# Row kurtosis reworked: split-row tiles, means through TensorE, batched final statistics and a hand-ordered schedule

A Trainium2 kernel in Tile, reviewed for correctness before it was run.

## The reference

~~~python
import numpy as np
def setup_inputs():
    rows, cols = 1024, 8192
    return {"x": np.random.randn(rows, cols).astype(np.float32)}
def reference(x: np.ndarray) -> np.ndarray:
    mean = np.mean(x, axis=-1, keepdims=True)
    std = np.std(x, axis=-1, keepdims=True)
    z = (x - mean) / (std + 1e-8)
    return (np.mean(z ** 4, axis=-1) - 3).astype(np.float32)
import numpy as _np_drawn
_drawn = setup_inputs
def setup_inputs():
    _np_drawn.random.seed(19975280)
    return _drawn()
~~~

## The kernel before

This version passed the check below.

~~~python
from contextlib import ExitStack
import concourse.bass as bass
import concourse.tile as tile
from concourse import bass_utils, mybir
from concourse._compat import with_exitstack
@with_exitstack
def kernel_body(
    ctx: ExitStack,
    tc: tile.TileContext,
    x: bass.AP,
    out: bass.AP,
):
    nc = tc.nc
    f32 = mybir.dt.float32
    f16 = mybir.dt.float16
    AO = mybir.AluOpType
    AF = mybir.ActivationFunctionType
    n_rows, n_cols = x.shape
    P = 128
    assert n_rows % P == 0
    n_tiles = n_rows // P
    inv_n = 1.0 / float(n_cols)
    neg_inv_n = -inv_n
    n_f = float(n_cols)
    NBUF = 5
    big = ctx.enter_context(tc.tile_pool(name="big", bufs=NBUF))
    dummy = ctx.enter_context(tc.tile_pool(name="dummy", bufs=1))
    small = ctx.enter_context(tc.tile_pool(name="small", bufs=1))
    scalpool = ctx.enter_context(tc.tile_pool(name="scalpool", bufs=n_tiles))
    C_R = 2304
    C_L = n_cols - C_R
    pending = []
    allS = []
    for it in range(n_tiles):
        r0 = it * P
        xf = big.tile([P, n_cols], f32)
        nc.sync.dma_start(out=xf, in_=x[r0:r0 + P, :])
        xh = xf.bitcast(f16)
        T2 = xh[:, :n_cols]
        T1 = xh[:, n_cols:2 * n_cols]
        s2 = scalpool.tile([P, 1], f32)
        s4a = scalpool.tile([P, 1], f32)
        s4b = scalpool.tile([P, 1], f32)
        neg_mu = scalpool.tile([P, 1], f32)
        allS.append((s2, s4a, s4b, neg_mu))
        dummyA = dummy.tile([P, n_cols], f16)
        with tc.high_priority():
            nc.vector.tensor_scalar(
                out=dummyA, in0=xf, scalar1=neg_inv_n, scalar2=0.0,
                op0=AO.mult, op1=AO.add, accum_out=neg_mu,
            )
        nc.scalar.activation(
            out=T2, in_=xf, func=AF.Square, bias=neg_mu, accum_out=s2,
        )
        pending.append((T1, T2, s4a, s4b))
        if len(pending) > 2:
            pT1, pT2, ps4a, ps4b = pending.pop(0)
            nc.scalar.activation(
                out=pT1[:, :C_L], in_=pT2[:, :C_L], func=AF.Square, accum_out=ps4a,
            )
            nc.vector.tensor_tensor_reduce(
                out=pT1[:, C_L:], in0=pT2[:, C_L:], in1=pT2[:, C_L:], scale=1.0, scalar=0.0,
                op0=AO.mult, op1=AO.add, accum_out=ps4b,
            )
    for (pT1, pT2, ps4a, ps4b) in pending:
        nc.scalar.activation(
            out=pT1[:, :C_L], in_=pT2[:, :C_L], func=AF.Square, accum_out=ps4a,
        )
        nc.vector.tensor_tensor_reduce(
            out=pT1[:, C_L:], in0=pT2[:, C_L:], in1=pT2[:, C_L:], scale=1.0, scalar=0.0,
            op0=AO.mult, op1=AO.add, accum_out=ps4b,
        )
    krt = small.tile([P, n_tiles], f32)
    for it, (s2, s4a, s4b, neg_mu) in enumerate(allS):
        s4t = small.tile([P, 1], f32)
        nc.gpsimd.tensor_tensor(out=s4t, in0=s4a, in1=s4b, op=AO.add)
        iv = small.tile([P, 1], f32)
        nc.vector.reciprocal(iv, s2)
        iv2 = small.tile([P, 1], f32)
        nc.gpsimd.tensor_tensor(out=iv2, in0=iv, in1=iv, op=AO.mult)
        k = krt[:, it:it + 1]
        nc.gpsimd.tensor_tensor(out=k, in0=s4t, in1=iv2, op=AO.mult)
        nc.gpsimd.tensor_scalar(
            out=k, in0=k, scalar1=n_f, scalar2=-3.0, op0=AO.mult, op1=AO.add,
        )
    for it in range(n_tiles):
        nc.sync.dma_start(out=out[it * P:(it + 1) * P], in_=krt[:, it])
_INS = ['x']
_OUTS = [((1024,), 'float32')]
def kernel(**inputs):
    import numpy as _np
    import concourse.bacc as _bacc
    import concourse.tile as _tile
    from concourse import mybir as _mybir
    from concourse.bass_utils import run_bass_kernel_spmd as _run
    nc = _bacc.Bacc("TRN2", target_bir_lowering=False, num_devices=1)
    arrays, args = {}, []
    for name in _INS:
        a = _np.ascontiguousarray(inputs[name])
        if a.dtype.kind in "iu":
            a = a.astype(_np.int64)
        arrays[f"in_{name}_dram"] = a
        args.append(nc.dram_tensor(f"in_{name}_dram", a.shape, _mybir.dt.from_np(a.dtype), kind="ExternalInput").ap())
    for i, (shape, dtype) in enumerate(_OUTS):
        dt = _mybir.dt.from_np(_np.dtype(dtype))
        args.append(nc.dram_tensor(f"out_{i}_dram", shape, dt, kind="ExternalOutput").ap())
    with _tile.TileContext(nc) as tc:
        kernel_body(tc, *args)
    r = _run(nc, [arrays], core_ids=[0])
    got = tuple(r.results[0][f"out_{i}_dram"] for i in range(len(_OUTS)))
    return got[0]
~~~

## The change

The rewrite puts two half-rows of each of 64 rows on the 128 partitions, giving sixteen [128, 4096] tiles that stream through twelve SBUF slots. TensorE takes over the row sums with accumulated fp32 transposes. This leaves ScalarE and VectorE to share the squaring and fourth-power passes. Per-partition moments are collected in three batches and combined by selector matmuls. The order of work is written by hand so that the first batch retires inside the loop and the last group's tail stays short.

~~~diff
--- before.py
+++ after.py
@@ -2,90 +2,151 @@
 import concourse.bass as bass
 import concourse.tile as tile
 from concourse import bass_utils, mybir
 from concourse._compat import with_exitstack
+f32 = mybir.dt.float32
+bf16 = mybir.dt.bfloat16
+AO = mybir.AluOpType
+AF = mybir.ActivationFunctionType
+P = 128
+K = 2
+GROUPS = 16
+CHUNK = 1024
+SLOTS = 12
+ACT_S4 = 512
+LAST_ACT_S4 = 2304
+LAG_BATCH = 12
 @with_exitstack
 def kernel_body(
     ctx: ExitStack,
     tc: tile.TileContext,
     x: bass.AP,
     out: bass.AP,
 ):
     nc = tc.nc
-    f32 = mybir.dt.float32
-    f16 = mybir.dt.float16
-    AO = mybir.AluOpType
-    AF = mybir.ActivationFunctionType
     n_rows, n_cols = x.shape
-    P = 128
-    assert n_rows % P == 0
-    n_tiles = n_rows // P
-    inv_n = 1.0 / float(n_cols)
-    neg_inv_n = -inv_n
-    n_f = float(n_cols)
-    NBUF = 5
-    big = ctx.enter_context(tc.tile_pool(name="big", bufs=NBUF))
-    dummy = ctx.enter_context(tc.tile_pool(name="dummy", bufs=1))
-    small = ctx.enter_context(tc.tile_pool(name="small", bufs=1))
-    scalpool = ctx.enter_context(tc.tile_pool(name="scalpool", bufs=n_tiles))
-    C_R = 2304
-    C_L = n_cols - C_R
-    pending = []
-    allS = []
-    for it in range(n_tiles):
-        r0 = it * P
-        xf = big.tile([P, n_cols], f32)
-        nc.sync.dma_start(out=xf, in_=x[r0:r0 + P, :])
-        xh = xf.bitcast(f16)
-        T2 = xh[:, :n_cols]
-        T1 = xh[:, n_cols:2 * n_cols]
-        s2 = scalpool.tile([P, 1], f32)
-        s4a = scalpool.tile([P, 1], f32)
-        s4b = scalpool.tile([P, 1], f32)
-        neg_mu = scalpool.tile([P, 1], f32)
-        allS.append((s2, s4a, s4b, neg_mu))
-        dummyA = dummy.tile([P, n_cols], f16)
-        with tc.high_priority():
-            nc.vector.tensor_scalar(
-                out=dummyA, in0=xf, scalar1=neg_inv_n, scalar2=0.0,
-                op0=AO.mult, op1=AO.add, accum_out=neg_mu,
-            )
-        nc.scalar.activation(
-            out=T2, in_=xf, func=AF.Square, bias=neg_mu, accum_out=s2,
-        )
-        pending.append((T1, T2, s4a, s4b))
-        if len(pending) > 2:
-            pT1, pT2, ps4a, ps4b = pending.pop(0)
-            nc.scalar.activation(
-                out=pT1[:, :C_L], in_=pT2[:, :C_L], func=AF.Square, accum_out=ps4a,
-            )
-            nc.vector.tensor_tensor_reduce(
-                out=pT1[:, C_L:], in0=pT2[:, C_L:], in1=pT2[:, C_L:], scale=1.0, scalar=0.0,
-                op0=AO.mult, op1=AO.add, accum_out=ps4b,
-            )
-    for (pT1, pT2, ps4a, ps4b) in pending:
-        nc.scalar.activation(
-            out=pT1[:, :C_L], in_=pT2[:, :C_L], func=AF.Square, accum_out=ps4a,
-        )
+    R = P // K
+    W = n_cols // K
+    assert n_rows == GROUPS * R
+    neg_inv_n = -1.0 / float(n_cols)
+    AX = mybir.AxisListType.X
+    xpool = ctx.enter_context(tc.tile_pool(name="xpool", bufs=SLOTS))
+    const = ctx.enter_context(tc.tile_pool(name="const", bufs=1))
+    small = ctx.enter_context(tc.tile_pool(name="small", bufs=4))
+    fin = ctx.enter_context(tc.tile_pool(name="fin", bufs=1))
+    psum = ctx.enter_context(tc.tile_pool(name="psum", bufs=2, space=bass.MemoryType.PSUM))
+    psfin = ctx.enter_context(tc.tile_pool(name="psfin", bufs=1, space=bass.MemoryType.PSUM))
+    ctx.enter_context(tc.manual_schedule())
+    warm = const.tile([P, 1], f32, name="warm")
+    nc.vector.memset(warm, 0.0)
+    nc.scalar.activation(out=warm, in_=warm, func=AF.Square)
+    ident = const.tile([P, P], f32, name="ident")
+    nc.gpsimd.memset(ident, 1.0)
+    nc.gpsimd.affine_select(
+        out=ident, in_=ident, pattern=[[-1, P]], base=0,
+        channel_multiplier=1, compare_op=AO.is_equal, fill=0.0)
+    negcol = const.tile([P, 1], f32, name="negcol")
+    nc.gpsimd.memset(negcol, neg_inv_n)
+    sel = const.tile([P, R], f32, name="sel")
+    nc.gpsimd.memset(sel, neg_inv_n)
+    nc.gpsimd.affine_select(
+        out=sel, in_=sel, pattern=[[-K, R]], base=0,
+        channel_multiplier=1, compare_op=AO.is_ge, fill=0.0)
+    nc.gpsimd.affine_select(
+        out=sel, in_=sel, pattern=[[K, R]], base=K - 1,
+        channel_multiplier=-1, compare_op=AO.is_ge, fill=0.0)
+    one = const.tile([1, 1], f32, name="one")
+    nc.gpsimd.memset(one, 1.0)
+    batches = [list(range(LAG_BATCH)), list(range(LAG_BATCH, GROUPS - 1)), [GROUPS - 1]]
+    where = {}
+    for b in batches:
+        n = len(b)
+        sa = const.tile([P, 2 * n], f32, name=f"sa{b[0]}")
+        sd = const.tile([P, n], f32, name=f"sd{b[0]}")
+        for j, i in enumerate(b):
+            where[i] = (j, n, sa, sd)
+    xts = {}
+    tpss = {}
+    reds = {}
+    mpss = {}
+    def load(i):
+        xt = xpool.tile([P, W], f32, name="xt")
+        xts[i] = xt
+        src = x[i * R:(i + 1) * R, :].rearrange("r (k w) -> (r k) w", k=K)
+        for c in range(0, W, CHUNK):
+            nc.sync.dma_start(out=xt[:, c:c + CHUNK], in_=src[:, c:c + CHUNK])
+    def turn(i):
+        tps = psum.tile([P, P], f32, name="tps")
+        tpss[i] = tps
+        for c in range(0, W, P):
+            nc.tensor.matmul(tps, lhsT=xts[i][:, c:c + P], rhs=ident,
+                             start=c == 0, stop=c == W - P, is_transpose=True)
+    def reduce(i):
+        red = small.tile([P, P], f32, name="red")
+        reds[i] = red
+        nc.vector.tensor_reduce(
+            out=red.rearrange("p (r k) -> p r k", k=K),
+            in_=tpss[i].rearrange("p (r k) -> p r k", k=K).unsqueeze(2).to_broadcast([P, R, K, K]),
+            op=AO.add, axis=AX)
+    def mean(i):
+        mps = psum.tile([P, 1], f32, name="mps")
+        nc.tensor.matmul(mps, lhsT=reds[i], rhs=negcol, start=True, stop=True)
+        nmu = small.tile([P, 1], f32, name="nmu")
+        nc.scalar.copy(nmu, mps)
+        mpss[i] = nmu
+    def square(i):
+        j, n, sa, sd = where[i]
+        nc.scalar.activation(out=xts[i], in_=xts[i], func=AF.Square, bias=mpss[i],
+                             accum_out=sa[:, j:j + 1])
+    def fourth_act(i, c):
+        j, n, sa, sd = where[i]
+        nc.scalar.activation(out=xts[i][:, :c], in_=xts[i][:, :c], func=AF.Square,
+                             accum_out=sa[:, n + j:n + j + 1])
+    def fourth_dve(i, c):
+        j, n, sa, sd = where[i]
         nc.vector.tensor_tensor_reduce(
-            out=pT1[:, C_L:], in0=pT2[:, C_L:], in1=pT2[:, C_L:], scale=1.0, scalar=0.0,
-            op0=AO.mult, op1=AO.add, accum_out=ps4b,
-        )
-    krt = small.tile([P, n_tiles], f32)
-    for it, (s2, s4a, s4b, neg_mu) in enumerate(allS):
-        s4t = small.tile([P, 1], f32)
-        nc.gpsimd.tensor_tensor(out=s4t, in0=s4a, in1=s4b, op=AO.add)
-        iv = small.tile([P, 1], f32)
-        nc.vector.reciprocal(iv, s2)
-        iv2 = small.tile([P, 1], f32)
-        nc.gpsimd.tensor_tensor(out=iv2, in0=iv, in1=iv, op=AO.mult)
-        k = krt[:, it:it + 1]
-        nc.gpsimd.tensor_tensor(out=k, in0=s4t, in1=iv2, op=AO.mult)
-        nc.gpsimd.tensor_scalar(
-            out=k, in0=k, scalar1=n_f, scalar2=-3.0, op0=AO.mult, op1=AO.add,
-        )
-    for it in range(n_tiles):
-        nc.sync.dma_start(out=out[it * P:(it + 1) * P], in_=krt[:, it])
+            out=xts[i][:, c:], in0=xts[i][:, c:], in1=xts[i][:, c:], scale=1.0, scalar=0.0,
+            op0=AO.mult, op1=AO.add, accum_out=sd[:, j:j + 1])
+    def second_moment(b):
+        j, n, sa, sd = where[b[0]]
+        p2 = psfin.tile([n, R], f32, name="p2")
+        nc.tensor.matmul(p2, lhsT=sa[:, 0:n], rhs=sel, start=True, stop=True)
+        rec = fin.tile([n, R], f32, name="rec")
+        nc.vector.reciprocal(rec, p2)
+        rec2 = fin.tile([n, R], f32, name="rec2")
+        nc.vector.scalar_tensor_tensor(
+            out=rec2, in0=rec, scalar=-1.0, in1=rec, op0=AO.mult, op1=AO.mult)
+        return rec2
+    def finish(b, rec2):
+        j, n, sa, sd = where[b[0]]
+        p4 = psfin.tile([n, R], f32, name="p4")
+        nc.tensor.matmul(p4, lhsT=sa[:, n:2 * n], rhs=sel, start=True, stop=False)
+        nc.tensor.matmul(p4, lhsT=sd, rhs=sel, start=False, stop=True)
+        kr = fin.tile([n, R], f32, name="kr")
+        nc.vector.tensor_mul(kr, p4, rec2)
+        nc.vector.tensor_scalar_add(kr, kr, -3.0)
+        dst = out[b[0] * R:(b[0] + n) * R].rearrange("(g r) -> g r", r=R)
+        nc.sync.dma_start(out=dst, in_=kr)
+    L = GROUPS - 1
+    for i in range(GROUPS):
+        load(i)
+    for i in range(GROUPS):
+        turn(i)
+        reduce(i)
+        mean(i)
+        square(i)
+        if i >= 1:
+            fourth_dve(i - 1, ACT_S4)
+        if i < L:
+            fourth_act(i, ACT_S4)
+        if i == LAG_BATCH + 1:
+            finish(batches[0], second_moment(batches[0]))
+    rec2 = second_moment(batches[1])
+    rec2l = second_moment(batches[2])
+    fourth_act(L, LAST_ACT_S4)
+    fourth_dve(L, LAST_ACT_S4)
+    finish(batches[1], rec2)
+    finish(batches[2], rec2l)
 _INS = ['x']
 _OUTS = [((1024,), 'float32')]
 def kernel(**inputs):
     import numpy as _np
~~~

## The check

The check is the build for the chip, then a run in the instruction-level simulator with its race detector on. The run must end, and the outputs must be finite and agree with the reference within bounds. The ways it can end:

A. it passes
B. a data race: two accesses to the same memory (SBUF, PSUM or DRAM) that nothing orders, a PSUM bank conflict among them
C. a semaphore race: a wait that different increments can meet, or an increment or clear that is not ordered with a wait and can change what the wait sees
D. deadlock or hang: instructions wait on each other for ever, whether the build finds the cycle, the simulator stops, or the run times out
E. NaN or inf turns up in an output or on the way
F. wrong values: finite, but they differ from the reference by more than the check allows
G. a read of memory that was never written or still holds another tile's data, or an access out of bounds
H. the build refuses the kernel: no space, an operand or instruction that the hardware rules do not allow, or a check of the builder such as low-precision accumulation
I. the chip stops the program with an error

## The review, before the run

**Capacity.** `xpool` takes 12 × 16 KiB = 192 KiB per partition. `red` adds 2 KiB, and `ident`, `sel`, the `fin` tiles and the columns add roughly 2 KiB more. That is below the roughly 208 KiB which the Trainium skill's SBUF page calls usable. PSUM needs two banks each for `tps` and `mps` and one each for `p2` and `p4`, six of eight. No two of these tiles share a bank.

**Input slots.** All 16 loads are issued first on the sync queue. `load(12)` waits for tile 0, whose last use is `fourth_dve(0, ...)` at trip 1. `load(15)` waits for tile 3, released at trip 4. The first output DMA is issued at trip 13, behind loads that no longer depend on it. This closes if `manual_schedule()` fixes the order per engine. A strict order across all engines would already stop at `load(12)`.

**Loop dependencies.** The chain is `turn(i)` on PE, `reduce(i)` on DVE, the mean matmul on PE, then copy and `square(i)` on ACT. `fourth_dve(i-1)` follows `reduce(i)` and needs only `square(i-1)`. Two `tps` and `mps` buffers and four `red` and `nmu` buffers suffice. The two fourth-power pieces touch disjoint columns, `:c` and `c:`.

**Batch completeness.** The batches are groups 0–11, 12–14 and 15. Batch 0 finishes at trip 13, after `fourth_dve(11)` at trip 12. Group 14's DVE part runs at trip 15, and group 15's parts run before its `finish`. Every column of `sa` and `sd` is written before a matmul reads it. The differing names `sa0`, `sa12`, `sa15` should keep those tiles on separate tags.

**Values.** The two `affine_select` calls leave `sel` at −1/8192 for p − 2r in {0, 1}. Thus `p2` = −var, `rec2` = −1/var² and `p4` = −m4, so the product is m4/var². The reduce sums both halves of a row and repeats the sum for both partitions, and `negcol` gives −mean. Accumulating fp32 transposes is unusual. The skill's PSUM page denies accumulation to 1- and 2-byte transposes and says an fp32 transpose sets the written bit. Losing chunks would only shift a mean that is already close to zero for this input.

**Operands.** `tensor_mul(kr, p4, rec2)` has one PSUM input. The half-row rearrange merges with a uniform stride of 4096. The output views are [n, 64].

**Final-statistics slots.** This is the least trusted place. `fin` has `bufs=1`, and every call of `second_moment` creates `rec2 = fin.tile([n, R], f32, name="rec2")` on the same tag. For batch 0, `finish(batches[0], second_moment(batches[0]))` consumes the tile at once. The tail instead does this:

`rec2 = second_moment(batches[1])`
`rec2l = second_moment(batches[2])`
...
`finish(batches[1], rec2)`

Two `rec2` tiles must be live together with one slot. The DVE order in the tail is:

1. Reciprocal for batch 1.
2. `scalar_tensor_tensor` into batch 1's `rec2`.
3. Reciprocal for batch 2.
4. `scalar_tensor_tensor` into batch 2's `rec2`.
5. `fourth_dve(L, LAST_ACT_S4)`.
6. `tensor_mul(kr, p4, rec2)` for batch 1.

Step 4 needs the slot that only step 6 releases, and step 6 is behind step 4 on the same engine. The earlier `p2` and `rec` reuses close, since steps 1 and 2 read the old tiles before the new writes. `rec2` does not.

A free scheduler could run batch 1's `finish` before step 4, because its inputs do not depend on batch 2. `ctx.enter_context(tc.manual_schedule())` appears to remove that freedom. The build should then find a slot whose release can never be reached. The remaining doubt is whether that mode lets a blocked instruction be passed.

**Races and semaphores.** The code writes none by hand, and all tile accesses are tracked.

Chances: A 14, B 2, C 1, D 73, E 1, F 2, G 3, H 3, I 1.

Forecast: D

## The result

The version deadlocked.

~~~text
DeadlockException: Deadlock detected!
Tile rec2_868 (needed by I-869, InstTensorScalarPtr from kernel.py::116) is waiting for a slot of tag 'rec2' (without tag= or offset=, a tile's tag is its name) of pool 'fin' (bufs=1); all of that tag's slots are held by rec2_862.
Tile p4_879 (needed by I-880, InstMatmult from kernel.py::122) is waiting for a slot of tag 'p4' (without tag= or offset=, a tile's tag is its name) of pool 'psfin' (bufs=1); all of that tag's slots are held by p4_872.
If the tiles on a line above must be live at the same time, raise bufs= for their tag or give some of them another tag.
  line 168, in kernel: with _tile.TileContext(nc) as tc:
~~~

## The repair

A later version passed the same check. Against the failing version:

~~~diff
--- before.py
+++ after.py
@@ -32,7 +32,7 @@
     xpool = ctx.enter_context(tc.tile_pool(name="xpool", bufs=SLOTS))
     const = ctx.enter_context(tc.tile_pool(name="const", bufs=1))
     small = ctx.enter_context(tc.tile_pool(name="small", bufs=4))
-    fin = ctx.enter_context(tc.tile_pool(name="fin", bufs=1))
+    fin = ctx.enter_context(tc.tile_pool(name="fin", bufs=3))
     psum = ctx.enter_context(tc.tile_pool(name="psum", bufs=2, space=bass.MemoryType.PSUM))
     psfin = ctx.enter_context(tc.tile_pool(name="psfin", bufs=1, space=bass.MemoryType.PSUM))
     ctx.enter_context(tc.manual_schedule())
~~~

## Why

The fault is one slot for two tiles that must be live together.

The pool is `fin = ctx.enter_context(tc.tile_pool(name="fin", bufs=1))`. Each call of `second_moment` makes `rec2 = fin.tile([n, R], f32, name="rec2")`, and a tile without a tag takes its name as its tag. The tail calls `rec2 = second_moment(batches[1])` and `rec2l = second_moment(batches[2])` before `finish(batches[1], rec2)` has read the first result.

The printed numbers match a count through the tail, one number for each tile and each instruction:

1. Batch 1's `rec2` is tile 862, and I-863 is the `scalar_tensor_tensor` that writes it.
2. Batch 2's `p2`, matmul, `rec` and reciprocal take 864 to 867.
3. Batch 2's `rec2` is tile 868, written by I-869, the waiter in the message.
4. `fourth_act` and `fourth_dve` for the last group take 870 and 871.
5. `finish(batches[1], rec2)` takes 872 to 878: `p4_872`, two matmuls, `kr`, the multiply (876), the add and the DMA.
6. `finish(batches[2], rec2l)` begins with `p4_879` and its matmul I-880.

In code order the holder `rec2_862` comes first, the waiter `rec2_868` second, and the holder's last reader, multiply 876, third. I-869 and 876 are both VectorE instructions. By this result, `ctx.enter_context(tc.manual_schedule())` keeps each engine in the written order, so 876 stands behind I-869. I-869 waits for the slot that 876 would release, and the cycle is closed.

The second line of the message is a consequence. The holder `p4_872` comes before the waiter `p4_879` in code order. TensorE went on to write `p4_872`, but its reader is again the multiply 876. I-880 therefore waits for an instruction stuck behind I-869. Since `p4_872` took its slot although its first write comes after I-869 in the code, the fixed order holds per engine and not across engines.

The repair changes one line, to `bufs=3` on `fin`. Batch 2's `rec2` then gets its own slot, I-869 proceeds, 876 follows and `p4_872` is released. This cures the fault, because both values now have storage at the same time. `psfin` stays at one buffer in the passing version, which confirms that the `p4` line was not a cause.

By the count, two slots would do: batch 0's multiply has released its slot earlier in VectorE order. That is not run. Calling `finish(batches[1], rec2)` before `second_moment(batches[2])` should also remove the cycle (not run).

The larger `bufs` also gives `rec` and `kr` three slots. The deadlock does not need these: `rec` is read by the `scalar_tensor_tensor` before the next reciprocal, and `kr` is read by its output DMA on another queue. The extra cost is six tiles of 256 bytes per partition.

The evidence does not settle whether a free scheduler would have avoided the cycle. Its independent inputs suggest that it could have run 876 earlier (not run).

## On a chip

The build stopped, so no program reached a chip. The Trainium skill's TensorE page gives VectorE a strict FIFO queue, so the same wait put into a program would leave I-869 blocked by a release that comes behind it. Had the wait simply been left out, batch 2 would by the code overwrite part of batch 1's `rec2` before it is read; neither case was run.

## The review in hindsight

The forecast was right, and so was the cause. The deciding step was to write out the VectorE order of the tail and set it against the slot count: "Step 4 needs the slot that only step 6 releases, and step 6 is behind step 4 on the same engine." The tool names the same tag and pool, and by the count its I-869 is step 4.

The review also read `manual_schedule()` correctly as a fixed order per engine. It tested that reading against `load(12)`, which a strict order across all engines would have blocked.

One gap is small but real. The tail check closed the reuses of `p2` and `rec` but did not follow `p4`, which is also a one-slot tag used by both final `finish` calls. Tracing it would have shown that TensorE also stops there, waiting for the same VectorE multiply, and would have predicted the second line of the message as a symptom.

## What to carry to other kernels

When a helper that allocates a tile is called twice before the first result is consumed, count the tiles of that tag live at once against `bufs`. Under a hand-fixed order, find the holder's last reader and check whether it stands behind the waiting write on the same engine. When a deadlock message lists several tags, look first for a wait whose holder can be released only by a later instruction of the waiter's own engine; a cycle can also run through several engines. The other lines may be consequences, as `p4` was here.
